# A change to a kernel

A Trainium2 kernel in raw Bass. Each change is traced through the code before it is run; then its result is given, and at the end why.

## The inputs

From the reference program:

~~~python
D_MODEL = 1024
BATCH = 1
SEQ = 256
DEPTH = 2
DEC_BATCH = 1
DEC_SEQ = 1024
PAST_LEN = 256
GRID_W = 64
N_ATTN_LAYERS = (DEPTH + 1) // 2
N_REC_LAYERS = DEPTH // 2
HY_WIDTH = D_MODEL // 2
HEAD_DIM = 64
ATTN_HEADS = (D_MODEL // 2) // HEAD_DIM
KV_HEADS = ATTN_HEADS // 4
KV_GROUP = ATTN_HEADS // KV_HEADS
Q_BLOCK = 128
ROPE_THETA = 10000.0
FILTER_BANDS = 16
FILTER_EMB = 2 * FILTER_BANDS + 1
FILTER_HIDDEN = 64
E_IN = 3 * HY_WIDTH + (ATTN_HEADS + 2 * KV_HEADS) * HEAD_DIM
REC_HEAD_DIM = 128
REC_HEADS = D_MODEL // REC_HEAD_DIM
REC_CHUNK = 32
N_EXPERTS = 16
EXPERT_HIDDEN = D_MODEL
CAPACITY_FACTOR = 2
EPS = 1e-6
HYENA_SLOW_DECAY = -math.log(1e-2) / 1.5
HYENA_FAST_DECAY = -math.log(1e-2) / 0.3
kernel_name = 'hybrid_diffusion_hyena_gqa_hgrn2_ec_step'
~~~

The reference program's inputs, by name, type and shape:

~~~text
x_prompt: float32 [1, 256, 1024]
x_sample: float32 [1, 1024, 1024]
cache_k: float32 [1, 1, 256, 2, 64]
cache_v: float32 [1, 1, 256, 2, 64]
state_rec: float32 [1, 1, 2, 8, 128, 128]
c: float32 [1, 1024]
c_ctx: float32 [1024]
mod_w: float32 [2, 1024, 6144]
mod_b: float32 [2, 6144]
norm_mix_g: float32 [2, 1024]
norm_ffn_g: float32 [2, 1024]
e_w_in: float32 [1, 1024, 2304]
e_conv_w: float32 [1, 3, 1536]
e_conv_b: float32 [1, 1536]
f_w1: float32 [1, 33, 64]
f_b1: float32 [1, 64]
f_freq: float32 [1, 64]
f_w2: float32 [1, 64, 64]
f_b2: float32 [1, 64]
f_w3: float32 [1, 64, 512]
f_decay: float32 [1, 512]
hy_bias: float32 [1, 512]
q_norm_g: float32 [1, 64]
k_norm_g: float32 [1, 64]
e_w_out: float32 [1, 1024, 1024]
r_w_in: float32 [1, 1024, 5120]
r_lb_logits: float32 [1, 2, 1024]
r_onorm_g: float32 [1, 1024]
r_w_out: float32 [1, 1024, 1024]
router_w: float32 [2, 1024, 16]
moe_w_gu: float32 [2, 16, 1024, 2048]
moe_w_down: float32 [2, 16, 1024, 1024]
final_norm_g: float32 [1024]
~~~

## The kernel

This version passes the check below. Parts that the changes do not touch are left out, as marked.

~~~python
import math
from contextlib import ExitStack
import numpy as np
import concourse.bass as bass
from concourse import mybir
F32 = mybir.dt.float32
U32 = mybir.dt.uint32
ALU = mybir.AluOpType
ACT = mybir.ActivationFunctionType
AX_X = mybir.AxisListType.X
P = 128
D = 1024
KD = D // P
LC, LL = 256, 1024
T = LC + LL
NT = T // P
CT = LC // P
DEPTH = 2
EPS = 1e-6
HW = D // 2
HD, NH, NKV = 64, 8, 2
PAST = 256
RH, RD = 8, 128
NE = 16
FH = D
CAP = [2 * LC // NE, 2 * LL // NE]
PIECES = [(0, 2, 0), (2, 4, 1), (6, 4, 1)]
SEQS = [(0, LC), (LC, LL)]
ROWS = {}
# ... lines 30 to 35 left out
class Count:
    def __init__(self, sem, start=0):
        self.sem, self.start, self.n = sem, start, 0
# ... lines 39 to 44 left out
    def link(self, eng, ins):
        self.give(ins)
        self.wait(eng)
def scope(nc, ctx, tag):
    sems = []
    def clear():
        if sems:
            nc.clear_and_free_semaphores(sems)
            nc.all_engine_barrier()
    ctx.callback(clear)
    def sb(name, shape, dt=F32):
        return ctx.enter_context(nc.sbuf_tensor(f"{tag}_{name}", shape, dt))
    def ps(name, shape, dt=F32):
        return ctx.enter_context(nc.psum_tensor(f"{tag}_{name}", shape, dt))
    def sem(name):
# ... lines 60 to 65 stand in the diff
KH = KD // 2
class LayerModulation:
    def __init__(self, nc, A, S, layer, w, psm, pst, sb, sem):
        self.nc, self.A, self.S, self.layer, self.w, self.psm, self.pst = nc, A, S, layer, w, psm, pst
        self.row, self.brow = sb("row", [P, MOD_G, 512]), sb("brow", [P, MOD_G, 512])
        self.bias_in, self.bias_zero, self.w_used, self.row_ready = sem("bias_in"), sem("bias_zero"), sem("w_used"), sem("row_ready")
        self.col_tr, self.tr_used, self.stored = sem("col_tr"), sem("tr_used"), sem("stored")
        self.w_in = [sem(f"mod_in{i}") for i in range(MOD_RING)]
# ... lines 74 to 146 left out
def modulation(nc, A, S, filt, room):
    with ExitStack() as ctx:
        sb, ps, sem = scope(nc, ctx, "mod")
# ... lines 150 to 155 left out
        block = ctx.enter_context(nc.Block())
        @block.sync
        def _(sp):
            n = 0
            for name, (at, rows) in ROWS.items():
                src = A[name]
                flat = {1: "(r p) -> r p", 2: "a (r p) -> (a r) p", 3: "a b (r p) -> (a b r) p"}[len(src.shape)]
                sp.dma_start(pack[at:at + rows, :], src.rearrange(flat, p=P)).then_inc(pack_in, 16)
                n += 16
            assert n == 16 * len(ROWS)
            sp.dma_start(S["ident"][:, :], A["k_ident"]).then_inc(pack_in, 16)
        filter_tensor, filter_scalar, filter_vector = hyena_filter(nc, A, filt, room, block, sb, ps, sem)
        @block.sync
        def _(sp):
            mod.load_weights(sp)
        @block.scalar
        def _(act):
            mod.load_bias(act)
            act.wait_ge(col_ready, 1)
            at = ROWS["c_ctx"][0]
            nc.scalar.activation(S["scond"][:, :, :].rearrange("p c k -> p (c k)"), S["vec"][:, at:at + 2 * KD],
                                 ACT.Silu).then_inc(cond_ready, 1)
            for part in range(4):
                filter_scalar(act, part)
            mod.store(act)
        @block.tensor
        def _(pe):
            pe.wait_ge(pack_in, 16 * (len(ROWS) + 1))
            nc.tensor.transpose(pst[:, 0:NROWS], pack[0:NROWS, :], S["ident"][0:NROWS, 0:NROWS]).then_inc(packed, 1)
            filter_tensor(pe, 0)
            pe.wait_ge(cond_ready, 1)
            for g in range(MOD_G):
                mod.multiply(pe, g)
                filter_tensor(pe, g + 1)
            mod.transpose(pe)
        @block.vector
        def _(dve):
            mod.zero(dve)
            dve.wait_ge(packed, 1)
            nc.vector.tensor_copy(S["vec"][:, :], pst[:, 0:NROWS]).then_inc(col_ready, 1)
            filter_vector(dve, 0)
            for g in range(MOD_G):
                mod.add_bias(dve, g)
# ... lines 199 to 205 stand in the diff
        junk = sb("junk", [P, 2, D])
        ssq, rstd = sb("ssq", [P, NT]), sb("rstd", [P, NT])
        NPS = 6
        pst = [ps(f"ps{i}", [P, 512]) for i in range(NPS)]
        x_in = [sem(f"x{t}") for t in range(NT)]
        squared, inverted, v_steps, rooted, scaled, tr, ev_a, ev_v = (sem(n) for n in (
            "squared inverted v rooted scaled tr ev_a ev_v").split())
        block = ctx.enter_context(nc.Block())
        units = [(t0, n, c, k) for t0, n, c in PIECES for k in range(KD)]
        groups = [(t0, n) for t0, n, _ in PIECES]
        @block.sync
# ... lines 217 to 222 stand in the diff
                for t in range(t0, t0 + n):
                    act.wait_ge(x_in[t], 16)
                    if t >= 2:
                        act.wait_ge(squared, t - 1)
                    nc.scalar.activation(junk[:, t % 2, :], x[:, t, :], ACT.Square,
                                         accum_out=ssq[:, t:t + 1]).then_inc(squared, 1)
                act.wait_ge(inverted, g + 1)
                nc.scalar.activation(rstd[:, t0:t0 + n], rstd[:, t0:t0 + n], ACT.Sqrt).then_inc(rooted, 1)
            for u, (t0, n, c, k) in enumerate(units):
                if u % 2 == 0:
                    act.wait_ge(tr, u + 1)
                    nc.scalar.activation(hnT[:, k, t0 * P:(t0 + n) * P], pst[u % NPS][:, 0:n * P], ACT.Identity,
                                         bias=S["modcol"][:, layer, shift, c, k:k + 1],
                                         scale=S["modcol"][:, layer, scale, c, k:k + 1]).then_inc(ev_a, 1)
# ... lines 237 to 253 left out
        def _(pe):
            for u, (t0, n, c, k) in enumerate(units):
                pe.wait_ge(scaled, t0 + n)
                if u >= NPS:
                    prev = u - NPS
                    pe.wait_ge(ev_v if prev % 2 else ev_a, prev // 2 + 1)
                for i in range(n):
# ... lines 261 to 277 stand in the diff
        ZAT = {0: 1, LC: LC + 3}
# ... lines 279 to 291 stand in the diff
                pe.wait_ge(u_ready, i + 1)
                for g, (t0, n, _) in enumerate(PIECES):
# ... lines 294 to 344 left out
                    r = nc.vector.tensor_scalar(out[:, o:o + ln], z[:, tile % NZ, a:a + ln], S["vec"][:, wc:wc + 1],
                                                S["vec"][:, bc:bc + 1], ALU.mult, ALU.add)
# ... lines 347 to 358 left out
def hyena_filter(nc, A, filt, room, block, sb, ps, sem):
# ... lines 360 to 374 left out
    loaded, v_steps, mm, sined, w_ready, h_mm, h_ready, a_ready, summed, ab, abs_ready = (
        sem("loaded"), sem("f_v"), sem("mm"), sem("sined"), sem("w_ready"), sem("h_mm"), sem("h_ready"),
        sem("a_ready"), sem("summed"), sem("ab"), sem("abs_ready"))
    LOADS = 9 * 16
    steps = Count(v_steps)
    @block.sync
    def _(sp):
        for dst, src in ((feats, A["k_feats"]), (w1, A["f_w1"][0]), (w2, A["f_w2"][0]), (w3, A["f_w3"][0]),
                         (offs, A["k_offsets"])):
            sp.dma_start(dst[:, :], src).then_inc(loaded, 16)
        for j, name in enumerate(("f_b1", "f_freq", "f_b2")):
            sp.dma_start(cols[:, j:j + 1], A[name][0].rearrange("(p a) -> p a", a=1)).then_inc(loaded, 16)
        sp.dma_start(decay[:, :], A["f_decay"].broadcast_to([P, HW])).then_inc(loaded, 16)
# ... lines 388 to 423 left out
    def vector(dve, part):
# ... lines 425 to 443 left out
        else:
# ... lines 445 to 448 left out
            for t in range(NT):
                nc.vector.tensor_tensor(filt[:, t, :], filt[:, t, :], rsum[:, 0 if t < CT else 1, :], ALU.mult)
    return tensor, scalar, vector
CONV = [
# ... lines 453 to 464 stand in the diff
        U, H = sb("U", [P, 2, 2, HW]), sb("H", [P, 2, 2, HW])
        cross = sb("cross", [P, 2, 2, HW])
# ... lines 467 to 493 stand in the diff
                c, f = units[n]
                t0, tt, fw = (0, 1, 96) if c == 0 else (CT, 4, P)
# ... lines 496 to 515 left out
            def inverse_c():
# ... lines 517 to 519 left out
                for ch in range(4):
                    for a in range(2):
                        for r in range(2):
                            at = (ch % 2) * 2 * P + a * P
# ... lines 524 to 555 left out
        def _(act):
            def evens(n, j, bank, done):
                fw = CONV[units[n][0]][1]
                act.wait_ge(done, n + 1)
                if n or j:
                    act.wait_ge(y_ready if j == 0 else split_u, n if j == 0 else n + 1)
                nc.scalar.activation(even[0:fw, :, :], bank[0:fw, 0, :, :], ACT.Copy).then_inc(copied, 1)
            for n in range(NUNIT):
                evens(n, 0, psu, u_mm)
                evens(n, 1, psh, h_mm)
        @block.vector
        def _(dve):
            steps = Count(v_steps)
            TT, STT = nc.vector.tensor_tensor, nc.vector.scalar_tensor_tensor
            def split(n, j, x, bank, done):
                fw = CONV[units[n][0]][1]
                dve.wait_ge(copied, 2 * n + j + 1)
                TT(x[0:fw, 0, :, :], even[0:fw, :, :], bank[0:fw, 1, :, :], ALU.add)
                TT(x[0:fw, 1, :, :], even[0:fw, :, :], bank[0:fw, 1, :, :], ALU.subtract).then_inc(done, 1)
# ... lines 575 to 589 left out
            def outputs(c, ch, a, src):
                o, ln = SEQS[c]
                at = ROWS["hy_bias"][0] + ch
# ... lines 593 to 595 left out
            for n in range(NUNIT):
# ... lines 597 to 599 left out
                if n == 1:
                    dve.wait_ge(c_mm, 1)
                    for ch in range(4):
                        for a in range(2):
                            at = (ch % 2) * 2 * P + a * P
# ... lines 605 to 611 left out
                    outputs(1, ch, a, (psu, psh)[a][:, ch // 2, ch % 2, :])
# ... lines 613 to 624 stand in the diff
        ck = sb("ck", [P, PAST // P, NKV, HD])
        ckd = sb("ckd", [P, PAST // P, NKV, 2, HD])
        ra, rb = sb("ra", [P, NHQ, 2, 2, 16]), sb("rb", [P, NHQ, 2, 2, 16])
        cos, sin = sb("cos", [P, LL // P, 2, 16]), sb("sin", [P, LL // P, 2, 16])
        gain = sb("gain", [P, 2, HD])
        ss = sb("ss", [P, NT, NHQ])
        psq = [ps(f"psq{i}", [P, 512]) for i in range(2)]
# ... lines 632 to 638 stand in the diff
            sem("tr"), sem("tr_used"), sem("c_dup"), sem("stored"), sem("kv_out"), sem("gains"))
# ... lines 640 to 647 stand in the diff
            sp.dma_start(gain[:, 1, :], A["k_norm_g"].broadcast_to([P, HD])).then_inc(loaded, 16)
            sp.dma_start(ck[:, :, :, :], A["cache_k"][0, 0].rearrange("(t p) g d -> p t g d", p=P)).then_inc(loaded, 16)
            sp.dma_start(v[:, CT:CT + PAST // P, :], A["cache_v"][0, 0].rearrange("(t p) g d -> p t (g d)", p=P)).then_inc(loaded, 16)
            for t in range(CT):
                sp.wait_ge(r_ready, t + 1)
                sp.dma_start(out_k[t * P:(t + 1) * P], z[:, t % 2, QW:]).then_inc(k_stored[t], 16)
# ... lines 654 to 660 left out
        def _(pe):
            def transposes(n, src_q, src_k):
# ... lines 663 to 670 left out
                m.then_inc(tr, 1)
            for t in range(NT + 1):
                if t < NT:
# ... lines 674 to 683 stand in the diff
                    m.then_inc(mm, 1)
# ... lines 685 to 722 left out
        def _(dve):
# ... lines 724 to 729 left out
            for t in range(NT):
# ... lines 731 to 756 left out
                if t >= 2:
# ... lines 758 to 767 stand in the diff
    groups = [[tl[g:g + 4] for g in range(0, len(tl), 4)] for tl in tiles]
    gfirst = [sum(len(g) for g in groups[:i]) for i in range(N + 1)]
# ... lines 770 to 777 stand in the diff
        t_ps = ps("t_ps", [P, 512])
        o_ps = ps("o_ps", [P, 512])
        qk, maxed, exped, normed, v_steps, tr, act_out, dve_out, pv, o_out = (
# ... lines 781 to 786 stand in the diff
                eng.wait_ge(act_out, n - d)
# ... lines 788 to 790 left out
        def _(pe):
# ... lines 792 to 807 left out
            def products(i, a0, a1):
# ... lines 809 to 858 left out
        def _(dve):
# ... lines 860 to 893 left out
            for i in range(N):
# ... lines 895 to 901 left out
                    normalise(i + 1, 1)
# ... lines 903 to 936 stand in the diff
                    sp.wait_ge(scaled, t - NB + 1)
                sp.dma_start(x[:, t % NB, :], x_in(t)).then_inc(x_ins[t % NB], 16)
        @block.gpsimd
        def _(pool):
            for t in range(NT):
                pool.wait_ge(scaled, t + 1)
                pool.dma_start(xn_dram[t * P:(t + 1) * P, :], xn[:, t % 2, :]).then_inc(xn_stored[t % 2], 16)
            for i in range(2):
                pool.wait_ge(xn_stored[i], 16 * len(range(i, NT, 2)))
        @block.tensor
        def _(pe):
            def transposes(t):
                pe.wait_ge(scaled, t + 1)
                if t:
                    pe.wait_ge(hn_out, t)
                for k in range(KD):
                    m = nc.tensor.transpose(pst[:, k * P:(k + 1) * P], xn[:, t % 2, k * P:(k + 1) * P], S["ident"][:, :])
                m.then_inc(tr, 1)
            for t in range(NT):
                if t >= NB:
                    pe.wait_ge(gated, t - NB + 1)
# ... lines 958 to 968 stand in the diff
            transposes(NT - 1)
        @block.vector
        def _(dve):
            steps = Count(v_steps)
            dve.wait_ge(g_in, 32)
# ... lines 974 to 1009 left out
SW = 256
def load_expert(sp, A, layer, w, w_in, j, e):
    if j < 8:
        jj, part = divmod(j, 2)
        c0 = part * FH + jj * SW
        src = A["moe_w_gu"][layer, e, :, c0:c0 + SW]
# ... lines 1016 to 1025 stand in the diff
        work = sb("work", [NE, T])
        top = sb("top", [NE, 2, max(CAP)])
        topi = sb("topi", [NE, 2, max(CAP)], U32)
        topf = sb("topf", [NE, 2, max(CAP)])
        lg = ps("lg", [P, 512])
# ... lines 1031 to 1038 stand in the diff
            ring = expert_w[:, :, :, :].rearrange("p j k n -> p (j k n)").rearrange("p (s j k n) -> p s j k n", s=MOD_RING, j=4, k=KH)
            mod = LayerModulation(nc, A, S, layer + 1, ring, pa, lg, sb, sem)
# ... lines 1041 to 1047 stand in the diff
                if mod and j % 4 == 0:
                    sp.wait_ge(mod.w_used, 4 * (MOD_RING + j // 4 + 1))
# ... lines 1050 to 1056 stand in the diff
                                         start=(k == 0), stop=(k == KD - 1), tile_position=(0, 32 * g))
            m.then_inc(mm, 1)
            pe.wait_ge(lt_out, 1)
            for g, (t0, n, _) in enumerate(PIECES):
# ... lines 1061 to 1087 left out
        def _(act):
            act.wait_ge(subbed, 1)
            nc.scalar.activation(aff[:, :, :], aff[:, :, :], ACT.Exp).then_inc(exped, 1)
            if mod:
                mod.load_bias(act)
                mod.store(act)
# ... lines 1094 to 1139 left out
def experts(nc, A, S, tag, layer, xn_dram, x_dram, idx, idx_four, gates, w, w_in, hnT):
    CP, CL = CAP
    CC = CP + CL
    NF = FH // P
    with ExitStack() as ctx:
        sb, ps, sem = scope(nc, ctx, tag)
# ... lines 1146 to 1154 left out
        xl_in, xc_in, gu_mm, silued, multiplied, tr, xT_out, ol_mm, oc_mm, ol_out, oc_out, l_added, c_added = (
            sem("xl_in"), sem("xc_in"), sem("gu_mm"), sem("silued"), sem("multiplied"), sem("tr"), sem("xT_out"),
            sem("ol_mm"), sem("oc_mm"), sem("ol_out"), sem("oc_out"), sem("l_added"), sem("c_added"))
        gate_in = sem("gate_in")
        block = ctx.enter_context(nc.Block())
        ring = hnT[:, :, :].rearrange("p k (s c) -> p k s c", c=CC)
# ... lines 1161 to 1324 left out
NZU = NT // 2
NP_STEPS = 3 * NZU + NT
def rec_order():
    def unit(h, d, ps, tail):
# ... lines 1329 to 1331 left out
        proj = lambda i: [((h, ("p", n - NP_STEPS)) if n >= NP_STEPS else (h + 1, ("p", n))) for n in ps[i] if n >= NP_STEPS or h + 1 < RH]
# ... lines 1333 to 1341 left out
        last = h == RH - 1
# ... lines 1343 to 1348 left out
    first = lambda *ns: [(0, ("p", n)) for n in ns]
# ... lines 1350 to 1352 left out
    for h in range(RH):
        ps0 = [[0], [1], [2], [3], [4, 5], [], [], [9, 10], [6, 7, 8]]
        if h == 0:
# ... lines 1356 to 1367 stand in the diff
        X, X8 = sb("X", [P, T]), sb("X8", [P, T])
        ring = sb("ring", [P, 5, T])
        Qi = sb("Qi", [P, 2, T])
        St = sb("St", [P, 2, NT, RD])
        kT = sb("kT", [P, NT, RD])
        AT = sb("AT", [P, NT, P])
# ... lines 1374 to 1383 left out
        lb = sb("lb", [P, 2, RH])
        oml = sb("oml", [P, 2, RH])
        lbt = sb("lbt", [P, 2, RH])
# ... lines 1387 to 1394 stand in the diff
             "z_mm z_out v lb_e lb_d q_clamped q_sig zc_clamped f_exp f_ready log_f x_ready tot_e pre exped "
             "post k_tr kT_out g_full g_free g_clamped g_sig o_out o_sq ms_ready rstd y_ready yT_ready fin_ready").split())
        a_steps = sem("a")
        block = ctx.enter_context(nc.Block())
# ... lines 1399 to 1413 left out
        @block.sync
        def _(sp):
# ... lines 1416 to 1439 stand in the diff
                i = NP_STEPS * h + n
                if n in (0, NZU, 2 * NZU):
                    pe.wait_ge(w_in[n // NZU], 16 * (h + 1))
                if n == 3 * NZU:
                    pe.wait_ge(w_in[3], 16 * (h + 1))
                    pe.wait_ge(w_in[4], 16 * (h + 1))
                if i >= 3:
                    pe.wait_ge(z_out, i - 2)
                for k in range(KD):
                    if n < 3 * NZU:
                        c0 = n % NZU * 2 * P
# ... lines 1451 to 1465 left out
            def step(h, tok):
# ... lines 1467 to 1500 left out
                    into_banks(h, "yT", lambda o, t: nc.tensor.transpose(o, y[:, t, :], S["ident"][:, :]))
# ... lines 1502 to 1587 left out
        def _(dve):
            steps = Count(v_steps)
            TT, TS, STT = nc.vector.tensor_tensor, nc.vector.tensor_scalar, nc.vector.scalar_tensor_tensor
# ... lines 1591 to 1625 left out
            def step(h, tok):
# ... lines 1627 to 1729 left out
                elif kind == "fin":
# ... lines 1731 to 1733 left out
                    for b, (t0, nt) in enumerate(BANKS):
# ... lines 1735 to 1739 left out
                        elif d == 1 and i == DK:
# ... lines 1741 to 1743 left out
                            last = TT(at, at, dtmp[:, 0:nt, :], ALU.add)
                        else:
                            j = {(0, L32): 0, (0, L16): 1, (0, L8): 2, (0, DK): 3, (1, L64): 4, (1, L32): 5, (1, L16): 6, (1, L8): 7}[(d, i)]
                            last = nc.vector.copy_predicated(at, maskb[:, j:j + 1, :].broadcast_to([P, nt, P]), src)
# ... lines 1748 to 1766 left out
                elif kind == "norm":
                    dve.wait_ge(o_sq, h + 1)
                    steps.link(dve, nc.vector.reduce_sum(ms[:, :], ring[:, 3, :].rearrange("p (t e) -> p t e", e=RD), AX_X))
                    TS(ms[:, :], ms[:, :], 1.0 / RD, EPS, ALU.mult, ALU.add).then_inc(ms_ready, 1)
                    g = zg[:, h % 2, :, :]
                    steps.link(dve, TT(g, g, y[:, :, :], ALU.mult))
                elif kind == "y":
                    dve.wait_ge(rstd, h + 1)
# ... lines 1775 to 1783 stand in the diff
                        dve.wait_ge(yT_ready, 3 * h + b + 1)
            at = ROWS["r_lb_logits"][0]
            logits = S["vec"][:, at:at + 2 * RH].rearrange("p (s h) -> p s h", s=2)
# ... lines 1787 to 1808 left out
def final_norm(nc, A, S, x_dram, out):
    with ExitStack() as ctx:
        sb, ps, sem = scope(nc, ctx, "fn")
# ... lines 1812 to 1815 left out
        x_in = [sem(f"x{t}") for t in range(NT)]
        g_in, squared, v_steps, inverted, rooted, ready, stored = (sem(n) for n in (
            "g_in squared v inverted rooted ready stored").split())
        block = ctx.enter_context(nc.Block())
        pairs = range(0, NT, 2)
        @block.sync
        def _(sp):
            for t in range(NT):
                sp.dma_start(x[:, t, :], x_dram[t * P:(t + 1) * P, :]).then_inc(x_in[t], 16)
                if t == 1:
                    sp.dma_start(gain[:, :], A["final_norm_g"].rearrange("(a d) -> a d", a=1).broadcast_to([P, D])).then_inc(g_in, 16)
            for t in range(NT):
                sp.wait_ge(ready, t + 1)
                sp.dma_start(out(t), x[:, t, :]).then_inc(stored, 16)
            sp.wait_ge(stored, 16 * NT)
        @block.scalar
        def _(act):
            for t0 in pairs:
                for t in (t0, t0 + 1):
                    act.wait_ge(x_in[t], 16)
                    if t >= 2:
                        act.wait_ge(squared, t - 1)
                    nc.scalar.activation(junk[:, t % 2, :], x[:, t, :], ACT.Square, accum_out=ssq[:, t:t + 1]).then_inc(squared, 1)
                act.wait_ge(inverted, t0 // 2 + 1)
                nc.scalar.activation(ssq[:, t0:t0 + 2], ssq[:, t0:t0 + 2], ACT.Sqrt).then_inc(rooted, 1)
        @block.vector
        def _(dve):
            steps = Count(v_steps)
            for t0 in pairs:
                dve.wait_ge(squared, t0 + 2)
                s = ssq[:, t0:t0 + 2]
                steps.link(dve, nc.vector.tensor_scalar(s, s, 1.0 / D, EPS, ALU.mult, ALU.add))
                nc.vector.reciprocal(s, s).then_inc(inverted, 1)
                dve.wait_ge(rooted, t0 // 2 + 1)
                if t0 == 0:
                    dve.wait_ge(g_in, 16)
                for t in (t0, t0 + 1):
                    nc.vector.scalar_tensor_tensor(x[:, t, :], x[:, t, :], ssq[:, t:t + 1], gain[:, :], ALU.mult, ALU.mult).then_inc(ready, 1)
def build_step(nc, A, O, W):
    def rows(t_dram):
        return lambda t: t_dram[t * P:(t + 1) * P, :]
# ... lines 1857 to 1886 stand in the diff
        def mixer(layer):
# ... lines 1888 to 1903 stand in the diff
    f32 = np.float32
    out = {"k_ident": np.eye(P, dtype=f32)}
    feats, offs = [], []
    for _, ln in SEQS:
# ... lines 1908 to 1914 left out
    for tag, (_, ln), (n, fw, nf) in (("c", SEQS[0], CONV[0]), ("l", SEQS[1], CONV[1])):
# ... lines 1916 to 1940 left out
_OUTS = [("y_prompt", (1, LC, D)), ("y_sample", (1, LL, D)), ("new_k", (1, 1, LC, NKV, HD)), ("new_v", (1, 1, LC, NKV, HD)),
         ("new_state", (1, 1, 2, RH, RD, RD))]
_SCRATCH = [("mod", (DEPTH, 2, 6 * D)), ("xm0", (T, D)), ("xm1", (T, D)), ("xn", (T, D)),
# ... lines 1944 to 1948 left out
    arrays, A = {}, {}
# ... lines 1950 to 1954 left out
        A[name] = nc.dram_tensor(f"in_{name}", a.shape, mybir.dt.from_np(a.dtype), kind="ExternalInput").ap()
    O = {name: nc.dram_tensor(f"out_{name}", shape, F32, kind="ExternalOutput").ap() for name, shape in _OUTS}
    W = {name: nc.dram_tensor(f"scratch_{name}", shape, F32, kind="Internal").ap() for name, shape in _SCRATCH}
# ... lines 1958 to 1960 left out
~~~

## The check

Each version is built for the chip and then run in the instruction-level simulator with its race detector on. The run must end, and the outputs must be finite and agree with the reference within bounds. A version can fail by a data race, a semaphore race, a deadlock, NaN or inf, wrong values, a read of memory that it has not written, or a refusal by the build. The simulator fills memory that was never written with NaN and refuses most reads of bytes that still belong to an earlier tile. The race detector takes semaphore waits and drains, with what follows from them, as order. Queue order serves between TensorE's matmuls and transposes, except in the row-tile case below; on another engine it does not order a compute instruction's write after an earlier compute instruction's read, whatever the distance. It also counts as data races, when nothing orders them, two engines on one PSUM bank and 32-partition quadrant, reads included; two matmuls from different row tiles of one tiling mode into one bank and quadrant; and two Pool instructions in which different Q7 cores both read or both write the same 16 partitions, the cores being counted from each operand's start partition. A wait on an engine's compute instruction covers its earlier compute instructions. Most reads of SBUF or PSUM bytes last written under another tensor's name are refused, padding included.

## Change 1, to the kernel above

~~~diff
--- before.py
+++ after.py
@@ -60,6 +60,13 @@
         sems.append(nc.alloc_semaphore(f"{tag}_{name}"))
         return sems[-1]
     return sb, ps, sem
+class Early:
+    def __init__(self, nc, sem, name, shape, offset, sems, dt=F32):
+        self.t = nc.alloc_sbuf_tensor_at(name, shape, dt, offset=offset)
+        self.loaded = [sem(f"{name}_in{i}") for i in range(sems)]
+SB_END = 229344
+EARLY = {"hin_w": SB_END - 40 * 1024, "cv_fwd": SB_END - 16 * 1024, "qkv_w": 141248 - 24 * 1024, "op0_w": SB_END - 32 * 1024,
+         "op0_gate": SB_END - 40 * 1024, "rt_w": 182 * 1024, "rec_w": SB_END - 20 * 1024, "op1_gate": SB_END - 28 * 1024}
 MOD_G = 3
 MOD_RING = 3
 MOD_SLOTS = 2 * MOD_G
@@ -199,7 +206,7 @@
                 filter_vector(dve, g + 1)
             dve.wait_ge(col_ready, 1)
             mod.columns(dve)
-def norm_transpose(nc, A, S, tag, x_dram, layer, shift, scale, hnT):
+def norm_transpose(nc, A, S, tag, x_dram, layer, shift, scale, hnT, next_loads):
     with ExitStack() as ctx:
         sb, ps, sem = scope(nc, ctx, tag)
         x = sb("x", [P, NT, D])
@@ -217,6 +224,7 @@
         def _(sp):
             for t in range(NT):
                 sp.dma_start(x[:, t, :], x_dram(t)).then_inc(x_in[t], 16)
+            next_loads(sp)
         @block.scalar
         def _(act):
             for g, (t0, n) in enumerate(groups):
@@ -261,17 +269,26 @@
                     m = nc.tensor.transpose(pst[u % NPS][:, i * P:(i + 1) * P], x[:, t0 + i, k * P:(k + 1) * P],
                                             S["ident"][:, :])
                 m.then_inc(tr, 1)
-def hyena_in(nc, A, S, hnT, x0, u, uT):
+def load_hyena_w(sp, A, early, i):
+    for part in range(3):
+        c0 = part * HW + i * P
+        sp.dma_start(early.t[:, i % 2, :, part, :],
+                     A["e_w_in"][0, :, c0:c0 + P].rearrange("(k p) n -> p k n", p=P)).then_inc(early.loaded[i % 2], 16)
+def load_conv_forward(sp, A, early, n):
+    if n == 0:
+        sp.dma_start(early.t[:, 0, 0, :, :, 0:96], A["k_fwd_c"].rearrange("p (a r f) -> p a r f", a=2, r=2)).then_inc(early.loaded[0], 16)
+    else:
+        sp.dma_start(early.t[:, n % 2, :, :, :, :].rearrange("p k a r f -> p (k a r f)"), A["k_fwd_l"][n - 1]).then_inc(early.loaded[n % 2], 16)
+def hyena_in(nc, A, S, hnT, x0, u, uT, early, fwd):
     NPS, NTR, NZ = 5, 3, 3
     with ExitStack() as ctx:
         sb, ps, sem = scope(nc, ctx, "hin")
-        w = sb("w", [P, 2, KD, 3, P])
+        w, w_in = early.t, early.loaded
         z = sb("z", [P, NZ, LC + 2 + LL + 2])
         x1 = sb("x1", [P, 2, T])
         hv = sb("hv", [P, 2, T])
         psm = [ps(f"psm{i}", [P, 512]) for i in range(NPS)]
         pst = [ps(f"pst{i}", [P, 512]) for i in range(NTR)]
-        w_in = [sem("w_in0"), sem("w_in1")]
         mm, z_ready, z_used, v_steps, u_ready, tr, tr_used, zeroed = (
             sem("mm"), sem("z_ready"), sem("z_used"), sem("v"), sem("u_ready"),
             sem("tr"), sem("tr_used"), sem("zeroed"))
@@ -279,13 +296,11 @@
         block = ctx.enter_context(nc.Block())
         @block.sync
         def _(sp):
-            for i in range(4):
-                if i >= 2:
-                    sp.wait_ge(mm, 9 * (i - 1))
-                for part in range(3):
-                    c0 = part * HW + i * P
-                    sp.dma_start(w[:, i % 2, :, part, :],
-                                 A["e_w_in"][0, :, c0:c0 + P].rearrange("(k p) n -> p k n", p=P)).then_inc(w_in[i % 2], 16)
+            for i in range(2, 4):
+                sp.wait_ge(mm, 9 * (i - 1))
+                load_hyena_w(sp, A, early, i)
+            for n in range(2):
+                load_conv_forward(sp, A, fwd, n)
         @block.tensor
         def _(pe):
             def transposes(i):
@@ -453,12 +468,12 @@
     (3 * LC // 2, 96, 1), (3 * LL // 2, 128, 3)]
 def span_tokens(tile):
     return slice(2 * P * (tile // 2) + tile % 2, 2 * P * (tile // 2 + 1), 2)
-def hyena_conv(nc, A, S, x0, u, uT, filt):
+def hyena_conv(nc, A, S, x0, u, uT, filt, early, qkv_w):
     units = [(0, 0)] + [(1, f) for f in range(CONV[1][2])]
     NUNIT = len(units)
     with ExitStack() as ctx:
         sb, ps, sem = scope(nc, ctx, "cv")
-        fwd = sb("fwd", [P, 2, 4, 2, 2, P])
+        fwd, f_in = early.t, early.loaded
         inv0, inv1 = sb("inv0", [P, 6, 512]), sb("inv1", [P, 4, 512])
         inv_c = inv1[0:96, 0, :].rearrange("p (a r m) -> p a r m", a=2, r=2)
         inv1_last = fwd[:, 0, 0:2, :, :, :].rearrange("p k a r f -> p (k a r f)").rearrange("p (j m) -> p j m", m=512)
@@ -467,27 +482,24 @@
         SD = sb("SD", [P, 3, 2, 2, HW])
         even = cross[:, 0, :, :]
         psu, psh = ps("psu", [P, 2, 2, 512]), ps("psh", [P, 2, 2, 512])
-        f_in = [sem(f"f_in{i}") for i in range(2)]
         ic_in, i0_in, i1_in, i2_in = sem("ic_in"), sem("i0_in"), sem("i1_in"), sem("i2_in")
         u_mm, h_mm, copied, split_u, split_h, v_steps, y_ready, c_mm, c_out, l_mm, l_out = (sem(n) for n in (
             "u_mm h_mm copied split_u split_h v y_ready c_mm c_out l_mm l_out").split())
         block = ctx.enter_context(nc.Block())
         @block.sync
         def _(sp):
-            for n, (c, f) in enumerate(units):
-                if n >= 2:
-                    sp.wait_ge(h_mm, n - 1)
-                if c == 0:
-                    sp.dma_start(fwd[:, n % 2, 0, :, :, 0:96], A["k_fwd_c"].rearrange("p (a r f) -> p a r f", a=2, r=2)).then_inc(f_in[n % 2], 16)
-                else:
-                    sp.dma_start(fwd[:, n % 2, :, :, :, :].rearrange("p k a r f -> p (k a r f)"), A["k_fwd_l"][f]).then_inc(f_in[n % 2], 16)
-                if n == 1:
-                    sp.dma_start(inv_c[:, :, :, :].rearrange("p a r m -> p (a r m)"), A["k_inv_c"]).then_inc(ic_in, 16)
+            sp.dma_start(inv_c[:, :, :, :].rearrange("p a r m -> p (a r m)"), A["k_inv_c"]).then_inc(ic_in, 16)
+            for n in range(2, NUNIT):
+                sp.wait_ge(h_mm, n - 1)
+                load_conv_forward(sp, A, early, n)
             sp.dma_start(inv0[:, :, :], A["k_inv_l"][0]).then_inc(i0_in, 16)
             sp.wait_ge(c_mm, 1)
             sp.dma_start(inv1[:, :, :], A["k_inv_l"][1, :, 0:4]).then_inc(i1_in, 16)
             sp.wait_ge(h_mm, NUNIT - 1)
             sp.dma_start(inv1_last, A["k_inv_l"][1, :, 4:6]).then_inc(i2_in, 16)
+            sp.wait_ge(u_mm, NUNIT)
+            for k in QKV_ORDER[0:6]:
+                load_qkv_w(sp, A, qkv_w, k)
         @block.tensor
         def _(pe):
             def forward(n, src, bank, phases):
@@ -613,12 +625,15 @@
 KT = NT + PAST // P
 def key_tile(t):
     return t if t < CT else t + PAST // P
-def qkv_in(nc, A, S, hnT, qT, kT, v, out_k, out_v):
+QKV_ORDER = [2, 3, 4, 5, 6, 7, 0, 1]
+def load_qkv_w(sp, A, early, k):
+    sp.dma_start(early.t[:, k, :], A["e_w_in"][0, k * P:(k + 1) * P, 3 * HW:]).then_inc(early.loaded[k], 16)
+def qkv_in(nc, A, S, hnT, qT, kT, v, out_k, out_v, early):
     QW, KW = NH * HD, NKV * HD
     NHQ = NH + NKV
     with ExitStack() as ctx:
         sb, ps, sem = scope(nc, ctx, "qkv")
-        w = sb("w", [P, KD, QW + 2 * KW])
+        w, w_in = early.t, early.loaded
         z = sb("z", [P, 2, QW + KW])
         sq = sb("sq", [P, 2, QW + KW])
         kd = sb("kd", [P, 2, NKV, 2, HD])
@@ -632,7 +647,6 @@
         pskv = [ps(f"pskv{i}", [P, 512]) for i in range(2)]
         ptq = [ps(f"ptq{i}", [P, 512]) for i in range(2)]
         ptk = [ps(f"ptk{i}", [P, 512]) for i in range(2)]
-        w_in = [sem(f"w_in{k}") for k in range(KD)]
         k_stored = [sem(f"k_stored{t}") for t in range(CT)]
         loaded, v_steps, mm, z_out, z_sq, inv, root, r_ready, tr, tr_used, c_dup, stored, kv_out, gains = (
             sem("loaded"), sem("v"), sem("mm"), sem("z_out"), sem("z_sq"), sem("inv"), sem("root"), sem("r_ready"),
@@ -640,8 +654,8 @@
         block = ctx.enter_context(nc.Block())
         @block.sync
         def _(sp):
-            for k in range(KD):
-                sp.dma_start(w[:, k, :], A["e_w_in"][0, k * P:(k + 1) * P, 3 * HW:]).then_inc(w_in[k], 16)
+            for k in QKV_ORDER[6:]:
+                load_qkv_w(sp, A, early, k)
             sp.dma_start(cos[:, :, :, :].rearrange("p t a f -> p t (a f)"), A["k_cos"]).then_inc(loaded, 16)
             sp.dma_start(sin[:, :, :, :].rearrange("p t a f -> p t (a f)"), A["k_sin"]).then_inc(loaded, 16)
             sp.dma_start(gain[:, 0, :], A["q_norm_g"].broadcast_to([P, HD])).then_inc(loaded, 16)
@@ -674,10 +688,10 @@
                     if t >= 2:
                         pe.wait_ge(z_out, t - 1)
                         pe.wait_ge(kv_out, t - 1)
-                    for k in range(KD):
+                    for k in QKV_ORDER:
                         if t == 0:
                             pe.wait_ge(w_in[k], 16)
-                        st = dict(start=(k == 0), stop=(k == KD - 1))
+                        st = dict(start=(k == QKV_ORDER[0]), stop=(k == QKV_ORDER[-1]))
                         x = hnT[:, k, t * P:(t + 1) * P]
                         nc.tensor.matmul(psq[t % 2][:, :], x, w[:, k, 0:QW], **st)
                         m = nc.tensor.matmul(pskv[t % 2][:, 0:2 * KW], x, w[:, k, QW:], **st)
@@ -758,10 +772,9 @@
                     dve.wait_ge(tr, t + 1)
                 nc.vector.tensor_copy(kd[:, t % 2, :, :, :], zt[:, QW:].rearrange("p (g a d) -> p g a d", g=NKV, a=1).broadcast_to([P, NKV, 2, HD])
                                       ).then_inc(r_ready, 1)
-def attention(nc, A, S, qT, kT, v, yT):
+def attention(nc, A, S, qT, kT, v, yT, p, pT, next_loads):
     pairs = [(pr, t, 0, CT) for pr in range(4) for t in range(CT)] + [(pr, t, CT, KT - CT) for pr in range(4) for t in range(CT, NT)]
     N = len(pairs)
-    KMAX = KT - CT
     chunks = [[(k, min(4, nk - k)) for k in range(0, nk, 4)] for _, _, _, nk in pairs]
     first = [sum(len(c) for c in chunks[:i]) for i in range(N + 1)]
     tiles = [[(r, a) for r in range(2) for a in range(nk)] for _, _, _, nk in pairs]
@@ -770,8 +783,6 @@
     by_dve = [g >= 3 for gr in groups for g in range(len(gr))]
     with ExitStack() as ctx:
         sb, ps, sem = scope(nc, ctx, "att")
-        p = sb("p", [P, 2, 2, KMAX * P])
-        pT = sb("pT", [P, 2, 2 * KMAX, P])
         top = sb("top", [P, 2 * N, 2])
         nmax, total = sb("nmax", [P, 2 * N]), sb("total", [P, 2 * N])
         s_ps = ps("s_ps", [P, 2, 3 * 512])
@@ -781,6 +792,9 @@
             sem("qk"), sem("maxed"), sem("exped"), sem("normed"), sem("v"), sem("tr"), sem("act_out"), sem("dve_out"),
             sem("pv"), sem("o_out"))
         block = ctx.enter_context(nc.Block())
+        @block.sync
+        def _(sp):
+            next_loads(sp)
         def copied(eng, n):
             d = sum(by_dve[:n])
             if n - d:
@@ -903,34 +917,34 @@
                 if i:
                     output(i - 1)
             output(N - 1)
-def out_proj_norm(nc, A, S, tag, w_dram, lhs, x_in, x_out, layer, hnT, xn_dram, lhs_dram=None):
+def load_out_w(sp, w, w_in, w_dram, ks):
+    for k in ks:
+        sp.dma_start(w(k), w_dram[k * P:(k + 1) * P, :]).then_inc(w_in[k], 16)
+def load_gate(sp, S, early, layer):
+    for c in range(2):
+        sp.dma_start(early.t[:, c, :], S["mod_dram"][layer, c:c + 1, 2 * D:3 * D].broadcast_to([P, D])).then_inc(early.loaded[0], 16)
+def load_router_w(sp, A, early, layer):
+    sp.dma_start(early.t[:, :, :], A["router_w"][layer].rearrange("(k p) e -> p k e", p=P)).then_inc(early.loaded[0], 16)
+def out_proj_norm(nc, A, S, tag, w, w_in, early_gate, lhs, lhs_in, x_in, x_out, layer, hnT, xn_dram, next_loads):
     NB = 3
     with ExitStack() as ctx:
         sb, ps, sem = scope(nc, ctx, tag)
-        w = sb("w", [P, KD, D])
-        gate = sb("gate", [P, 2, D])
+        gate, g_in = early_gate.t, early_gate.loaded[0]
         x = sb("x", [P, NB, D])
         xn = sb("xn", [P, 2, D])
         junk = sb("junk", [P, D])
         ssq, rstd = sb("ssq", [P, NT]), sb("rstd", [P, NT])
         psm = [ps(f"psm{i}", [P, D]) for i in range(NB)]
         pst = ps("pst", [P, D])
-        w_in = [sem(f"w_in{k}") for k in range(KD)]
-        l_in = [sem(f"l_in{k}") for k in range(KD)]
-        g_in, mm, products, gated, squared, v_steps, inverted, rooted, scaled, tr, hn_out = (sem(n) for n in (
-            "g_in mm products gated squared v inverted rooted scaled tr hn_out").split())
+        mm, products, gated, squared, v_steps, inverted, rooted, scaled, tr, hn_out = (sem(n) for n in (
+            "mm products gated squared v inverted rooted scaled tr hn_out").split())
         x_ins, stored = [sem(f"x_in{i}") for i in range(NB)], [sem(f"stored{i}") for i in range(NB)]
         xn_stored = [sem(f"xn_stored{i}") for i in range(2)]
         block = ctx.enter_context(nc.Block())
         mc = S["modcol"]
         @block.sync
         def _(sp):
-            for k in range(KD):
-                sp.dma_start(w[:, k, :], w_dram[k * P:(k + 1) * P, :]).then_inc(w_in[k], 16)
-                if lhs_dram is not None:
-                    sp.dma_start(lhs(k), lhs_dram[k]).then_inc(l_in[k], 16)
-            for c in range(2):
-                sp.dma_start(gate[:, c, :], S["mod_dram"][layer, c:c + 1, 2 * D:3 * D].broadcast_to([P, D])).then_inc(g_in, 16)
+            next_loads(sp)
             for t in range(NT):
                 if t >= NB:
                     sp.wait_ge(stored[t % NB], 16 * (t // NB))
@@ -958,11 +972,11 @@
                 for k in range(KD):
                     if t == 0:
                         pe.wait_ge(w_in[k], 16)
-                        if lhs_dram is not None:
-                            pe.wait_ge(l_in[k], 16)
+                        if lhs_in and k < len(lhs_in):
+                            pe.wait_ge(lhs_in[k], 16)
                     for h in range(2):
                         m = nc.tensor.matmul(psm[t % NB][:, h * 512:(h + 1) * 512], lhs(k)[:, t * P:(t + 1) * P],
-                                             w[:, k, h * 512:(h + 1) * 512], start=(k == 0), stop=(k == KD - 1))
+                                             w(k)[:, h * 512:(h + 1) * 512], start=(k == 0), stop=(k == KD - 1))
                 m.then_inc(mm, 1)
                 if t:
                     transposes(t - 1)
@@ -1016,10 +1030,10 @@
     else:
         src = A["moe_w_down"][layer, e, :, (j - 8) * SW:(j - 7) * SW]
     sp.dma_start(w[:, j, :, :], src.rearrange("(k p) n -> p k n", p=P)).then_inc(w_in[j], 16)
-def route(nc, A, S, tag, hnT, layer, idx, idx_four, gates, expert_w, expert_w_in, next_modulation=False):
+def route(nc, A, S, tag, hnT, layer, idx, idx_four, gates, early, expert_w, expert_w_in, next_modulation=False):
     with ExitStack() as ctx:
         sb, ps, sem = scope(nc, ctx, tag)
-        w = sb("w", [P, KD, NE])
+        w, w_in = early.t, early.loaded[0]
         lt = sb("lt", [P, 512])
         aff = sb("aff", [P, NT, NE])
         stat = sb("stat", [P, 2, NT])
@@ -1031,8 +1045,8 @@
         tok = ps("tok", [P, NT * NE])
         pa = [ps(f"pa{i}", [P, 512]) for i in range(3)]
         pt = ps("pt", [P, 4 * NE + NE // 4])
-        w_in, mm, lt_out, tr, v_steps, subbed, exped, aff_ready, back, copied, picked, tr2 = (
-            sem("w_in"), sem("mm"), sem("lt_out"), sem("tr"), sem("v"), sem("subbed"), sem("exped"), sem("aff_ready"),
+        mm, lt_out, tr, v_steps, subbed, exped, aff_ready, back, copied, picked, tr2 = (
+            sem("mm"), sem("lt_out"), sem("tr"), sem("v"), sem("subbed"), sem("exped"), sem("aff_ready"),
             sem("back"), sem("copied"), sem("picked"), sem("tr2"))
         mod = None
         if next_modulation:
@@ -1041,7 +1055,6 @@
         block = ctx.enter_context(nc.Block())
         @block.sync
         def _(sp):
-            sp.dma_start(w[:, :, :], A["router_w"][layer].rearrange("(k p) e -> p k e", p=P)).then_inc(w_in, 16)
             if mod:
                 mod.load_weights(sp)
             for j in range(8):
@@ -1050,7 +1063,7 @@
                 load_expert(sp, A, layer, expert_w, expert_w_in, j, 0)
         @block.tensor
         def _(pe):
-            pe.wait_ge(w_in, 16)
+            pe.wait_ge(w_in, 16 * (layer + 1))
             for k in range(KD):
                 for g, (t0, n, _) in enumerate(PIECES):
                     m = nc.tensor.matmul(lg[32 * g:32 * g + NE, 0:n * P], w[:, k, :], hnT[:, k, t0 * P:(t0 + n) * P],
@@ -1356,12 +1369,15 @@
             ps0[0:2] = [[NP_STEPS + n for n in range(18, 21)], [NP_STEPS + n for n in range(21, NP_STEPS)] + [0, 1]]
         o += unit(h, 0, ps0, None) + unit(h, 1, [[11], [12], [13], [14], [15, 16], [], []], [[17, 18], [19, 20, 21], [22, 23, 24]])
     return o
-def recurrence(nc, A, S, hnT, y_dram, out_state):
+def load_rec_w(sp, A, early, h, j):
+    part = (0, 2, 3, 1, 4)[j]
+    sp.dma_start(early.t[:, :, j, :], A["r_w_in"][0, :, part * D + h * RD:part * D + (h + 1) * RD]
+                 .rearrange("(k p) n -> p k n", p=P)).then_inc(early.loaded[j], 16)
+def recurrence(nc, A, S, hnT, y_dram, out_state, early, zc, yr_in, next_loads):
     with ExitStack() as ctx:
         sb, ps, sem = scope(nc, ctx, "rec")
         U8 = mybir.dt.uint8
-        w = sb("w", [P, KD, 5, RD])
-        zc = sb("zc", [P, 2, 3, T])
+        w, w_in = early.t, early.loaded
         zv = sb("zv", [P, 2, NT, RD])
         zg = sb("zg", [P, 2, NT, RD])
         kk = sb("kk", [P, T])
@@ -1387,8 +1403,7 @@
         pz = [ps(f"pz{i}", [P, 512]) for i in range(3)]
         pk = [ps(f"pk{i}", [P, 512]) for i in range(2)]
         pg = [ps(f"pg{i}", [P, 512]) for i in range(3)]
-        w_in, s0_in, consts, fin_out, y_out = (
-            [sem(f"w_in{j}") for j in range(5)], [sem("s0_in0"), sem("s0_in1")], sem("consts"), sem("fin_out"), sem("y_out"))
+        s0_in, consts, fin_out, y_out = [sem("s0_in0"), sem("s0_in1")], sem("consts"), sem("fin_out"), sem("y_out")
         (z_mm, z_out, v_steps, lb_e, lb_d, q_clamped, q_sig, zc_clamped, f_exp, f_ready, log_f, x_ready,
          tot_e, pre, exped, post, k_tr, kT_out, g_full, g_free, g_clamped, g_sig, o_out, o_sq, ms_ready, rstd, y_ready,
          yT_ready, fin_ready) = (sem(n) for n in (
@@ -1416,24 +1431,29 @@
             sp.dma_start(ring[:, 0, 0:8 * P], A["k_maskb"].rearrange("p m c -> p (m c)")).then_inc(consts, 16)
             sp.dma_start(maskf[:, :, :], A["k_maskf"]).then_inc(consts, 16)
             for h in range(RH):
-                for j, part in enumerate((0, 2, 3, 1, 4)):
-                    if h:
+                if h:
+                    for j in range(5):
                         sp.wait_ge(z_mm, NP_STEPS * (h - 1) + (NZU * (j + 1) if j < 3 else NP_STEPS))
-                    sp.dma_start(w[:, :, j, :], A["r_w_in"][0, :, part * D + h * RD:part * D + (h + 1) * RD]
-                                 .rearrange("(k p) n -> p k n", p=P)).then_inc(w_in[j], 16)
+                        load_rec_w(sp, A, early, h, j)
                 if h >= 2:
                     sp.wait_ge(g_free, 3 * use(h - 2, (1, INTER)) + 3)
                 sp.dma_start(s0[:, h % 2, :, :], A["state_rec"][0, 0, :, h].rearrange("s d e -> d s e")).then_inc(s0_in[h % 2], 16)
+            sp.wait_ge(z_mm, NP_STEPS * RH)
+            sp.wait_ge(yT_ready, 3 * (RH - 1))
+            next_loads(sp)
+            sp.wait_ge(y_out, 16 * (RH - 1))
+            for h in range(RH - 1):
+                sp.dma_start(hnT[:, h, :], y_dram[h]).then_inc(yr_in[h], 16)
         @block.gpsimd
         def _(pool):
             for h in range(RH):
                 for d in range(2):
                     pool.wait_ge(fin_ready, 2 * h + d + 1)
                     pool.dma_start(out_state[d, h], fin[:, d, :]).then_inc(fin_out, 16)
-                pool.wait_ge(yT_ready, 3 * (h + 1))
-                pool.dma_start(y_dram[h], ring[:, 1, :]).then_inc(y_out, 16)
+                if h + 1 < RH:
+                    pool.wait_ge(yT_ready, 3 * (h + 1))
+                    pool.dma_start(y_dram[h], ring[:, 1, :]).then_inc(y_out, 16)
             pool.wait_ge(fin_out, 32 * RH)
-            pool.wait_ge(y_out, 16 * RH)
         @block.tensor
         def _(pe):
             def project(h, n):
@@ -1775,9 +1795,10 @@
                     TT(y[:, :, :], zg[:, h % 2, :, :], wide(ms[:, :].rearrange("p (t a) -> p t a", a=1), RD), ALU.mult).then_inc(y_ready, 1)
                 elif kind == "fin_y":
                     at = ROWS["r_onorm_g"][0] + h
+                    dst = r1 if h + 1 < RH else hnT[:, h, :]
                     for b, (t0, nt) in enumerate(BANKS):
                         take(h, "yT", b)
-                        steps.link(dve, TS(r1[:, t0 * P:(t0 + nt) * P], pg[b][:, 0:nt * P], S["vec"][:, at:at + 1], None, ALU.mult))
+                        steps.link(dve, TS(dst[:, t0 * P:(t0 + nt) * P], pg[b][:, 0:nt * P], S["vec"][:, at:at + 1], None, ALU.mult))
                         nc.vector.tensor_copy(dtmp[:, 0, 2:3], tot8[:, 0, 0:1]).then_inc(g_free, 1)
                         dve.wait_ge(g_free, 3 * use(h, "yT") + b + 1)
                         nc.vector.tensor_copy(dtmp[:, 0, 3:4], tot8[:, 0, 0:1]).then_inc(yT_ready, 1)
@@ -1857,30 +1878,44 @@
     def x_tile(prompt, sample):
         return lambda t: (prompt[0, t * P:(t + 1) * P, :] if t < CT else sample[0, (t - CT) * P:(t - CT + 1) * P, :])
     with ExitStack() as ctx:
-        sb, _, _ = scope(nc, ctx, "step")
+        sb, _, sem = scope(nc, ctx, "step")
         S = {"ident": sb("ident", [P, P]), "vec": sb("vec", [P, NROWS]), "modcol": sb("modcol", [P, DEPTH, 6, 2, KD]),
              "scond": sb("scond", [P, 2, KD]), "mod_dram": W["mod"]}
         hnT = sb("hnT", [P, KD, T])
+        router_w = Early(nc, sem, "rt_w", [P, KD, NE], EARLY["rt_w"], 1)
         with ExitStack() as layer0:
             sb0, _, _ = scope(nc, layer0, "l0")
             filt = sb0("filt", [P, NT, HW])
             modulation(nc, A, S, filt, hnT)
             yh = sb0("yh", [P, 4, T])
-            with ExitStack() as proj:
-                sb1, _, _ = scope(nc, proj, "l0p")
-                norm_transpose(nc, A, S, "n0", x_tile(A["x_prompt"], A["x_sample"]), 0, 0, 1, hnT)
-                with ExitStack() as hy:
-                    sb2, _, _ = scope(nc, hy, "l0h")
-                    u, uT = sb2("u", [P, 4, T]), sb2("uT", [P, NT, HW])
-                    hyena_in(nc, A, S, hnT, yh, u, uT)
-                    hyena_conv(nc, A, S, yh, u, uT, filt)
+            hin_w = Early(nc, sem, "hin_w", [P, 2, KD, 3, P], EARLY["hin_w"], 2)
+            cv_fwd = Early(nc, sem, "cv_fwd", [P, 2, 4, 2, 2, P], EARLY["cv_fwd"], 2)
+            qkv_w = Early(nc, sem, "qkv_w", [P, KD, NH * HD + 2 * NKV * HD], EARLY["qkv_w"], KD)
+            op_w, gate = Early(nc, sem, "op0_w", [P, KD, D], EARLY["op0_w"], KD), Early(nc, sem, "op0_gate", [P, 2, D], EARLY["op0_gate"], 1)
+            ow = lambda k: op_w.t[:, k, :]
+            def load_hin(sp):
+                for i in range(2):
+                    load_hyena_w(sp, A, hin_w, i)
+            def load_op(sp):
+                load_out_w(sp, ow, op_w.loaded, A["e_w_out"][0], range(KD))
+                load_gate(sp, S, gate, 0)
+            norm_transpose(nc, A, S, "n0", x_tile(A["x_prompt"], A["x_sample"]), 0, 0, 1, hnT, load_hin)
+            with ExitStack() as hy:
+                sb2, _, _ = scope(nc, hy, "l0h")
+                u, uT = sb2("u", [P, 4, T]), sb2("uT", [P, NT, HW])
+                hyena_in(nc, A, S, hnT, yh, u, uT, hin_w, cv_fwd)
+                hyena_conv(nc, A, S, yh, u, uT, filt, cv_fwd, qkv_w)
+            ya = filt[:, :, :].rearrange("p t c -> p (t c)").rearrange("p (k t) -> p k t", k=4)
+            with ExitStack() as at:
+                sb1, _, _ = scope(nc, at, "l0a")
+                pp = [sb1("p", [P, 2, 2, (KT - CT) * P]), sb1("pT", [P, 2, 2 * (KT - CT), P])]
                 qT, kT, v = sb1("qT", [P, 4, T]), sb1("kT", [P, NKV, KT * P]), sb1("v", [P, KT, NKV * HD])
                 qkv_in(nc, A, S, hnT, qT, kT, v, O["new_k"].rearrange("b a t g d -> (b a t) (g d)"),
-                       O["new_v"].rearrange("b a t g d -> (b a t) (g d)"))
-                ya = filt[:, :, :].rearrange("p t c -> p (t c)").rearrange("p (k t) -> p k t", k=4)
-                attention(nc, A, S, qT, kT, v, ya)
-                out_proj_norm(nc, A, S, "op0", A["e_w_out"][0], lambda k: (yh if k < 4 else ya)[:, k % 4, :],
-                              x_tile(A["x_prompt"], A["x_sample"]), rows(W["xm0"]), 0, hnT, W["xn"])
+                       O["new_v"].rearrange("b a t g d -> (b a t) (g d)"), qkv_w)
+                attention(nc, A, S, qT, kT, v, ya, *pp, load_op)
+            out_proj_norm(nc, A, S, "op0", ow, op_w.loaded, gate, lambda k: (yh if k < 4 else ya)[:, k % 4, :], None,
+                          x_tile(A["x_prompt"], A["x_sample"]), rows(W["xm0"]), 0, hnT, W["xn"],
+                          lambda sp: load_router_w(sp, A, router_w, 0))
         idx = [sb("idx0", [CAP[0], NE], U32), sb("idx1", [CAP[1], NE], U32)]
         idx_four = sb("idx_four", [P, NE // 4], U32)
         gates = [sb("gates0", [CAP[0], NE]), sb("gates1", [CAP[1], NE])]
@@ -1888,16 +1923,29 @@
             with ExitStack() as mix:
                 sb1, _, sem1 = scope(nc, mix, f"mw{layer}")
                 w, w_in = sb1("w", [P, 12, KD, SW]), [sem1(f"w_in{j}") for j in range(12)]
-                route(nc, A, S, f"rt{layer}", hnT, layer, idx, idx_four, gates, w, w_in, next_modulation=layer + 1 < DEPTH)
+                route(nc, A, S, f"rt{layer}", hnT, layer, idx, idx_four, gates, router_w, w, w_in, next_modulation=layer + 1 < DEPTH)
                 experts(nc, A, S, f"moe{layer}", layer, W["xn"], W[f"xm{layer}"], idx, idx_four, gates, w, w_in, hnT)
         mixer(0)
-        norm_transpose(nc, A, S, "n2", rows(W["xm0"]), 1, 0, 1, hnT)
-        recurrence(nc, A, S, hnT, W["yr"], O["new_state"].rearrange("b r s h d e -> (b r s) h d e"))
-        with ExitStack() as layer1:
-            sb1, _, _ = scope(nc, layer1, "l1o")
-            yr = sb1("yr", [P, RH, T])
-            out_proj_norm(nc, A, S, "op1", A["r_w_out"][0], lambda k: yr[:, k, :], rows(W["xm0"]), rows(W["xm1"]), 1, hnT, W["xn"],
-                          W["yr"])
+        rec_w = Early(nc, sem, "rec_w", [P, KD, 5, RD], EARLY["rec_w"], 5)
+        def load_rec(sp):
+            for j in range(5):
+                load_rec_w(sp, A, rec_w, 0, j)
+        norm_transpose(nc, A, S, "n2", rows(W["xm0"]), 1, 0, 1, hnT, load_rec)
+        with ExitStack() as rec:
+            sb1, _, sem1 = scope(nc, rec, "l1")
+            zc = sb1("zc", [P, 2, 3, T])
+            yr_in = [sem1(f"yr_in{h}") for h in range(RH - 1)]
+            w_in = [sem1(f"op1_w_in{k}") for k in range(KD)]
+            gate = Early(nc, sem1, "op1_gate", [P, 2, D], EARLY["op1_gate"], 1)
+            first = zc[:, 0, :, :].rearrange("p a t -> p (a t)")
+            last = rec_w.t[:, :, :, :].rearrange("p k j n -> p (k j n)")
+            ow = lambda k: first[:, k * D:(k + 1) * D] if k < 3 else last[:, (k - 3) * D:(k - 2) * D]
+            def load_op(sp):
+                load_out_w(sp, ow, w_in, A["r_w_out"][0], range(KD))
+                load_gate(sp, S, gate, 1)
+            recurrence(nc, A, S, hnT, W["yr"], O["new_state"].rearrange("b r s h d e -> (b r s) h d e"), rec_w, zc, yr_in, load_op)
+            out_proj_norm(nc, A, S, "op1", ow, w_in, gate, lambda k: hnT[:, k, :], yr_in, rows(W["xm0"]), rows(W["xm1"]), 1, hnT,
+                          W["xn"], lambda sp: load_router_w(sp, A, router_w, 1))
         mixer(1)
         final_norm(nc, A, S, W["xm1"], x_tile(O["y_prompt"], O["y_sample"]))
 def constants():
~~~

### Trace

1. The hunks, in order:
- `Early`, `SB_END`, `EARLY`: tensors at fixed SBUF offsets, each with its own load semaphores in the caller's scope.
- `norm_transpose`: SP calls `next_loads` after the x loads.
- `hyena_in`: weights and `w_in` come from `early`; SP loads only i=2,3, then conv units 0,1.
- `hyena_conv`: `fwd` and `f_in` come from `early`; SP reordered; six slices of `qkv_w` loaded at the end.
- `qkv_in`: `w` early, k order 2..7,0,1.
- `attention`: `p`, `pT` passed in; a sync function added.
- `out_proj_norm`: weights and gate early, `lhs_in`, router load. `route`: `w` early, wait `16 * (layer + 1)`.
- `recurrence`: `rec_w` early, `zc` outer, op1 weights and y read back into `hnT`, head 7 written to `hnT` directly.
- `build_step`: scopes rearranged.

2. Where does the stack lie? After `vec`, `modcol`, `scond`, `hnT` come filt 20480 B, yh 20480, u 20480 and uT 20480. NROWS and the allocator's base are not printed. The constant `141248 - 24 * 1024` fits uT ending at 141248 if the base is near 16 KiB plus a little; the later addresses use that inference. Then u is 100288..120768 and uT 120768..141248.

3. `hin_w`: 2*8*3*128*4 = 24576 B at 188384..212960; `cv_fwd` 16384 B at 212960..229344. They abut without overlap. During n0, x ends at 141248 and junk at 149440, with small tensors after. In `hyena_in`, z (15408), x1 and hv (10240 each) end near 177136. Both early regions are clear of the live stack.

4. Hyena loads: i=0,1 go to slots 0,1 in n0, three DMAs per semaphore. i=2 waits `mm` 9, i=3 waits 18, the same reuse waits as the removed loop. The totals per semaphore stay 48, then 96.

5. Conv forward: n=0 writes slot 0, n=1 slot 1 from `k_fwd_l[0]`; the old f for unit n was n-1, so `[n - 1]` matches. NUNIT=4; n=2 waits `h_mm` 1, n=3 waits 2. `inv1_last` is a view of `cv_fwd` slot 0 and waits `h_mm` 3, so unit 2, the last slot 0 user, is finished. In conv the stack is inv0 12288, inv1 8192, U and H 8192 each, cross 8192, SD 24576: 69632 B, so 141248+69632 = 210880, below `cv_fwd` at 212960. SD overlies `hin_w`, which is dead by then.

6. `qkv_w` in conv: each slice is 3072 B. Slice 2 starts at 116672+6144 = 122816, inside uT; slice 7 ends at 141248, where inv0 starts. Slices 0,1 cover part of u, which `outputs` may still need. Does the load hit live data? uT feeds the forward product counted by `u_mm`, and SP does `wait_ge(u_mm, NUNIT)` before k=2..7. The last forward product over uT is then complete, while `u` stays whole. Slices 0,1 load only in `qkv_in`, after the conv block.

7. `qkv_in`: p takes 100288..120768 and pT 120768..141248, so `qkv_w` sits under p and pT, which nothing writes before `attention`. PE waits each `w_in[k]` at t=0. `start` is on k=2 and `stop` on k=1, matching the loop order. The Trainium skill has `first_mm` clear the written-bits over the whole bank, so the opening matmul must carry it; `psq` and `pskv` each get it first, in their own tensors.

8. `attention`: qT, kT and v end near 180160; top, nmax and total bring it to about 181440. `op0_gate` begins at 188384 and `op0_w` fills 196576..229344. The loads land above live tensors; the old occupants belonged to `qkv_in`, whose block has closed. `KMAX` was removed; whether an omitted line still names it is not visible.

9. op0: `w_in[k]` is awaited per k, and `g_in` reaches 32 from two 16s, as `dve.wait_ge(g_in, 32)` wants. The closures read `op_w`, `ow` and `gate` during the calls, before `ow` and `gate` are bound again for op1.

10. Router weight: 512 B at 186368. op0's stack ends near 125 KiB. In `route`, mw 98304 from about 59648, lt, aff, work, the three top tensors and the two modulation rows reach about 181300; omitted modulation lines could add to it, but nothing printed reaches 186368. Layer 0 waits 16, layer 1 waits 32, one DMA each.

11. `rec_w`: 8*5*128*4 = 20480 B at 208864..229344, loaded in n2, whose stack is far lower. Head h waits `16 * (h + 1)`; reloads keep the `z_mm` waits. The op1 gate lies at 200672..208864 and is written during the recurrence. Printed tensors there (zc 30720, zv and zg, kk, X and X8, ring, Qi, St, kT, AT) reach about 182500; ten lines of others are omitted, so the total cannot be formed. About 18 KB remains for y, s0, fin, masks and scratch.

12. op1 weights over live data? `first` is zc slot 0 (3840 floats, 3072 used), `last` is exactly 5*1024 floats of `rec_w`. SP waits `z_mm` at NP_STEPS*8, so every projection has read `rec_w` and `hnT`. It also waits `yT_ready` 21: head 6, the last even head, is through its output on DVE, and the ACT and PE work feeding that output precedes it by data. Head 7 uses slot 1.

13. y read back: Pool stores heads 0..6, so `y_out` totals 112, and SP waits exactly 112 before `hnT[:, h, :]` is loaded. A full count is what the skill requires before a DMA's data may be taken as landed. DVE writes only `hnT[:, 7, :]`, after transposes that follow the last projection on PE; the DMAs write rows 0..6. These are disjoint. Pool still waits `fin_out`.

14. In op1 `hnT` is both lhs and output. Matmul t reads columns of tile t; the hn write of tile t-1 follows `tr` of t-1, issued behind matmul t and after matmul t-1. So tile t-1 is read before it is replaced, and tile t lies in other columns. PE has awaited `yr_in[0..6]` at t=0, so DMA writes precede the in-place writes; k=7 is ordered by the end of the recurrence's block.

15. Semaphores: 27 early ones live in the step scope, 16 more in l1, each load awaited before its scope clears. SP's new tail waits only on PE, DVE and Pool, none of which wait on what follows it, so no cycle forms.

16. No fault follows from the printed lines. The riskiest new access is the op1 weight load into zc slot 0 and `rec_w` during head 7, closed by `sp.wait_ge(z_mm, NP_STEPS * RH)` and `sp.wait_ge(yT_ready, 3 * (RH - 1))`. The remaining doubt is the unseen recurrence tensors beneath the op1 gate, which would show as a data race. The forecast is a pass.

Verdict before the run: it passes the check (chance of passing: 76 in 100).

### Result

The version passed the check. It also gave the right result on a Trainium2 chip.

## Why change 1 passed

A near version failed with a data race:

~~~text
RaceCondition: Single-core race (core 0)
WRITE(rt_w_49) without proper synchronization with prior op WRITE(op0_gate_474) that updates step_op0_gate_in0 to 16, but this WRITE only waited on step_op0_gate_in0 >= 0 since its last clear or decrement (10 increments before that are not counted). Both are SDMA packets (numbered per (queue, engine) ring, over the whole run, in the order their producers registered them): prior is packets on HWDGE queue of SP (qSPDynamicHW) engines 0,1,2,3,4,5,6,7,8,9,10,11,12,13,14,15 (#99 on engine 0); current is packets on HWDGE queue of SP (qSPDynamicHW) engines 0,1,2,3,4,5,6,7,8,9,10,11,12,13,14,15 (#101  [cut]
[cut]
~~~

From that version to this one:

~~~diff
--- before.py
+++ after.py
@@ -67,5 +67,5 @@
 SB_END = 229344
 EARLY = {"hin_w": SB_END - 40 * 1024, "cv_fwd": SB_END - 16 * 1024, "qkv_w": 141248 - 24 * 1024, "op0_w": SB_END - 32 * 1024,
-         "op0_gate": SB_END - 40 * 1024, "rt_w": 187 * 1024, "rec_w": SB_END - 20 * 1024, "op1_gate": SB_END - 28 * 1024}
+         "op0_gate": SB_END - 40 * 1024, "rt_w": 182 * 1024, "rec_w": SB_END - 20 * 1024, "op1_gate": SB_END - 28 * 1024}
 MOD_G = 3
 MOD_RING = 3
~~~

The weakest place is the fixed address of the router weight. `load_router_w` runs first on SP in `out_proj_norm`, through `next_loads(sp)`, while the gate loaded during `attention` by `load_gate` may still be landing and DVE has yet to use it. No SP wait on the gate's semaphore stands between them, so only disjoint bytes protect the pair.

`"rt_w": 182 * 1024` gives that: 186368 to 186880 (8*16*4 = 512 bytes), below `op0_gate`, which starts at 229344 - 40960 = 188384 and ends at 196576.

In the near version `187 * 1024` put the tensor at 191488 to 192000, inside the gate. The message names exactly this pair: a write of `rt_w_49` against an earlier write of `op0_gate_474`, with `step_op0_gate_in0` waited only to >= 0. Both packets are on SP's HWDGE queue. The DMA skill page says that a shared queue or engine does not order two DMAs, and only a full completion count does, so the message and the page agree. The address line is the only line of that edit. Besides the race, the router load would overwrite gate bytes; what that would do to values was not run.

The trace in hindsight. The forecast was right. The closest deciding work is step 10, which puts the router weight at 186368 with 512 bytes, with step 8's gate at 188384; neither compares the two, though the gap is 188384 - 186880 = 1504 bytes.
False in step 10: "op0's stack ends near 125 KiB". From 100288, `x` 12288, `xn` 8192 and `junk` 4096 end at 124864, about 122 KiB plus small tensors; nothing turns on it. Step 8 is also incomplete in "the old occupants belonged to `qkv_in`": `op0_w` overlies `cv_fwd` too, at 212960 to 229344, last used in `hyena_conv`; that block has also closed, so nothing turns on it.
Step 16 named the op1 weight load as riskiest; the near version shows the router weight beside the gate was a live risk it left unnamed.
Step 2's allocator base was inferred, and steps 8, 10 and 11 rested on left-out lines (`KMAX`, modulation lines, recurrence tensors). The pass settles those doubts for this build.

To carry over. When prefetches go to hand-set SBUF addresses, compare each range with every other fixed range live at the load, not only with the allocator's stack; two DMAs on one queue into overlapping bytes are not ordered by the queue, and a wait by the issuing engine for the first one's full semaphore count orders them.
